# A change to a kernel

A Trainium2 kernel in raw Bass. Each change is traced through the code before it is run; then its result is given, and at the end why.

## The inputs

From the reference program:

~~~python
D_MODEL = 1024
BATCH = 1
SEQ = 256
DEPTH = 2
D_A = D_MODEL // 2
HEAD_A = 64
N_HEADS_A = D_A // HEAD_A
LORA_DECAY = 64
LORA_ICLR = 64
LORA_GATE = 128
N_DIR = 2
C_RWKV = 3 * D_A + N_DIR * LORA_DECAY + N_DIR * LORA_ICLR + LORA_GATE
RWKV_SPLITS = [D_A, 2 * D_A, 3 * D_A, 3 * D_A + N_DIR * LORA_DECAY,
               3 * D_A + N_DIR * LORA_DECAY + N_DIR * LORA_ICLR]
DECAY_SCALE = math.exp(-0.5)
GN_EPS = 64e-5
HEAD_B = 64
D_B = D_MODEL // 2
N_HEADS_B = D_B // (2 * HEAD_B)
C_ATTN = 3 * D_B
ALIBI_MAX_EXP = 8.0
Q_BLOCK = 128
N_BRANCH = 2
C_IN = C_RWKV + C_ATTN + N_BRANCH * D_MODEL
D_FF = ((8 * D_MODEL // 3 + 127) // 128) * 128
NORM_EPS = 1e-6
GRID_W = 64
CTX_LEN = 256
N_EVEN = (DEPTH + 1) // 2
N_ODD = DEPTH // 2
HEAD_DIM = 64
ATTN_HEADS = 8
KV_HEADS = 2
GQA_GROUP = ATTN_HEADS // KV_HEADS
WINDOW = 128
ATTN_BLOCK = 128
ROPE_BASE = 10000.0
GMLP_GROUPS = 8
GMLP_DIM = 64
CHUNK = 128
Q_W = ATTN_HEADS * HEAD_DIM
KV_W = KV_HEADS * HEAD_DIM
def setup_inputs(seed=0):
    out = dict(first_inputs(seed))
    for name, value in second_inputs(seed + 1).items():
        if name != "x":
            out[name + "_2"] = value
    return out
def setup_inputs(seed=0):
    import zlib
    import numpy as np
    out = dict(_drawn_inputs(seed))
    spreads = {}
    factors = {'norm_ffn1': 3.026,
     'k_k': 5.515,
     'ln_x_g': 5.241,
     'ln_x_b': 4.5,
     'q_gain': 4.32,
     'k_gain': 4.563,
     'subln_g': 3.882,
     'norm_ffn2': 3.954,
     'ctx_2': 3.808,
     'norm1_g_2': 6.81,
     'norm2_g_2': 35.608,
     'attn_sink_2': 8.0,
     'gmlp_b_s_2': 32.531,
     'pool_scale_2': 30.259}
    for name, (base, spread) in spreads.items():
        noise = np.random.default_rng([zlib.crc32(name.encode()), seed]).standard_normal(out[name].shape)
        drawn = base * np.exp(spread * noise) if base else spread * noise
        out[name] = __import__('jax').numpy.asarray(drawn.astype(out[name].dtype))
    for name, factor in factors.items():
        out[name] = (out[name] * factor).astype(out[name].dtype)
    return out
~~~

## The kernel

This version passes the check below. Parts that the changes do not touch are left out, as marked.

~~~python
import math
from contextlib import ExitStack
import numpy as np
import concourse.bass as bass
from concourse import mybir
F32 = mybir.dt.float32
F32R = mybir.dt.float32r
U32 = mybir.dt.uint32
ALU = mybir.AluOpType
ACT = mybir.ActivationFunctionType
AX = mybir.AxisListType
P = 128
D = 1024
SEQ = 256
NT = SEQ // P
KC = D // P
DEPTH = 2
BANK = 512
DA = D // 2
HA = 64
NHA = DA // HA
# ... lines 22 to 25 left out
D_FF = ((8 * D // 3 + 127) // 128) * 128
NF = D_FF // P
DECAY_SCALE = math.exp(-0.5)
GN_EPS = 64e-5
EPS = 1e-6
# ... lines 31 to 37 left out
PH, NK, TOPK = 8, 128, 16
# ... lines 39 to 42 left out
HEADS = NT * PH
# ... lines 44 to 46 left out
FINE = (0, 1, 2, 4, 6, 8)
# ... lines 48 to 59 left out
    before = [row < col, row > col]
# ... lines 61 to 100 left out
class Ops:
    def __init__(self, nc, eng, vector):
        self.nc, self.eng, self.on_vector = nc, eng, vector
# ... lines 104 to 109 left out
    def mul(self, out, a, b, free=False):
        return self.tt(out, a, b, ALU.mult, free)
    def add(self, out, a, b, free=False):
        return self.tt(out, a, b, ALU.add, free)
    def sub(self, out, a, b, free=False):
        return self.tt(out, a, b, ALU.subtract, free)
    def ts(self, out, a, s1, op0, s2=None, op1=None, free=False):
        self._order(free)
        if op1 is None:
            return self.nc.vector.tensor_scalar(out, a, s1, None, op0)
        return self.nc.vector.tensor_scalar(out, a, s1, s2, op0, op1)
# ... lines 121 to 123 left out
    def dot(self, out, a, b, total, free=False):
# ... lines 125 to 127 left out
    def sum(self, out, a, free=False):
        self._order(free)
        return self.nc.vector.reduce_sum(out, a, AX.X)
# ... lines 131 to 138 left out
    def recip(self, out, a, free=False):
        self._order(free)
        return self.nc.vector.reciprocal(out, a)
    def fn(self, out, a, func, scale=1.0, bias=0.0, total=None, free=False):
        self._order(free)
        kw = {} if total is None else {"accum_out": total}
        return self.nc.scalar.activation(out, a, func, bias=bias, scale=scale, **kw)
class Semaphores:
    def __init__(self, nc, ctx, names):
        self.sets = [{name: ctx.enter_context(nc.semaphore(f"{name}_{half}")) for name in names} for half in range(2)]
        self.now = 0
# ... lines 150 to 155 left out
class Kernel:
    def __init__(self, nc, ctx, sems):
        self.nc, self.ctx = nc, ctx
        self.sem, self.names = Semaphores(nc, ctx, sems), 0
        self.rows = [ctx.enter_context(nc.semaphore(f"row{r}")) for r in range(RING)]
        self.row_uses = [0] * RING
        self.arrived = [ctx.enter_context(nc.semaphore(f"arrived{u}")) for u in range(6)]
        self.fills = [0] * 6
        self.preloaded = False
        self.table, self.place = constant_table()
        self.table_dram = nc.inline_tensor(self.table, name="shape_constants").ap()
        self.C = self.sb("constants", [P, self.table.shape[1]])
        self.X = self.sb("residual", [P, NT, D])
# ... lines 169 to 172 left out
        self.squares = self.sb("square_sums", [P, NT, 2])
        self.junk = self.sb("squares_out", [P, BANK])
        self.raw = self.sb("raw_weights", [P, 2, TILE])
# ... lines 176 to 179 left out
    def begin(self, ctx, at=0):
        base = -(-self.nc.sbuf_base // 32) * 32
# ... lines 182 to 200 left out
        self.sem.now = 1 - self.sem.now
# ... lines 202 to 207 left out
def first_stage(k, a, lam, wts):
    nc = k.nc
    S = k.sem
    with nc.Block() as block:
        @block.sync
# ... lines 213 to 233 stand in the diff
                init = 0.8 - 0.6 * math.exp(-0.3 * l)
                nc.vector.memset(lam[:, l, 0:1], init)
                nc.vector.memset(lam[:, l, 1:2], 1.0 - init)
    k.clear()
def turn_stage(k, jobs):
# ... lines 239 to 241 left out
    with nc.Block() as block:
# ... lines 243 to 251 left out
        def _(dve):
            for n, (sources, dst) in enumerate(jobs):
                if n % 2 == 0:
                    dve.wait_ge(turned, n + 1)
                    nc.vector.tensor_copy(dst, k.bank(n % 8, len(sources), P)).then_inc(copied_v, 1)
        @block.scalar
        def _(act):
            for n, (sources, dst) in enumerate(jobs):
                if n % 2 == 1:
                    act.wait_ge(turned, n + 1)
                    nc.scalar.copy(dst, k.bank(n % 8, len(sources), P)).then_inc(copied_s, 1)
# ... lines 263 to 273 left out
def norm_stage(k, x, gain, out, scale_row=None, shift_row=None, ahead=None, turned_to=None, extra=()):
    nc = k.nc
    loaded, squared, rooted = k.sem["loaded"], k.sem["squared"], k.sem["rooted"]
    group = lambda to, n: to[:, n % 2 * 4:n % 2 * 4 + 4, n // 2 * P:n // 2 * P + P]
    reduced = k.sem["reduced"]
    with ExitStack() as c:
        g = k.sb("gain", [P, D], ctx=c)
        junk = k.sb("junk", [P, D], ctx=c)
        ss = k.sb("square_sums", [P, NT], ctx=c)
        rs = k.sb("root", [P, NT], ctx=c)
# ... lines 284 to 309 left out
                        pe.wait_ge(k.sem["stored"], n // 2 + 1)
# ... lines 311 to 330 left out
                    last.then_inc(k.sem["stored"], 1)
# ... lines 332 to 346 left out
class Split:
    def __init__(self, hi, lo):
        self.hi, self.lo = hi, lo
    def __getitem__(self, at):
        return Split(self.hi[at], self.lo[at])
    def rearrange(self, *a, **kw):
        return Split(self.hi.rearrange(*a, **kw), self.lo.rearrange(*a, **kw))
def split_sb(k, name, shape, ctx, at=(0, 0)):
    both = []
    for half, line in zip(("_hi", "_lo"), at):
# ... lines 357 to 394 left out
class Weights:
    def __init__(self, tiles, pieces, depth=2, start=0):
        self.tiles, self.pieces, self.depth, self.start = tiles, pieces, depth, start
    def place(self, t, u):
        return ((u if self.depth == 2 else t) + self.start) % self.depth
    def sem(self, t, u):
        return self.place(t, u) + (0 if self.depth == 2 else 2)
    def raw(self, k, t, u):
        room = k.raw[:, :, :].rearrange("p a n -> p (a n)")
        n = 2 * TILE // self.depth
        return room[:, self.place(t, u) * n:(self.place(t, u) + 1) * n]
    def load(self, k, sp, t, u):
        for at, shape, src in self.pieces(t):
            n = int(np.prod(shape))
            names = "ab"[:len(shape)]
            dst = self.raw(k, t, u)[:, at:at + n].rearrange(f"p ({' '.join(names)}) -> p {' '.join(names)}",
                                                            **dict(zip(names, shape)))
            sp.dma_start(dst, src).then_inc(k.arrived[self.sem(t, u)], 16)
    def per_tile(self):
        return 16 * len(self.pieces(0))
# ... lines 415 to 426 left out
def row_weights(w, tiles, width, kc=KC, **places):
# ... lines 428 to 445 stand in the diff
    return Weights(kc // step, lambda t: [(0, (step, D), view[:, bass.ds(t * step, step), :])], 4, start)
def half_weights(w, lo, hi):
    view = w.rearrange("(k p) n -> p k n", p=P)
    half = KC // 2
    return Weights((hi - lo) // BANK * 2, lambda t: [(0, (half, BANK), view[:, t % 2 * half:(t % 2 + 1) * half,
                                                                           lo + t // 2 * BANK:lo + (t // 2 + 1) * BANK])])
def preload(k, sp, wts):
    for t in range(min(wts.depth, wts.tiles)):
        wts.load(k, sp, t, t % 2)
    k.preloaded = True
class SideSums:
    BOTH = ((1, 7), (1, 4))
    HALF = KC // 2
    BLOCKS = ([(0, 4), (0, 0), (0, 5), (0, 6), (0, 7), (0, 8), (0, 9), (0, 1), (0, 10), (0, 11), (1, 10), (1, 11)],
              [(1, 0), (0, 2), (1, 1), (1, 2), (0, 3), (1, 3), (1, 4), (1, 5), (1, 6), (1, 7), (1, 8), (1, 9)])
    def __init__(self, k, tiles, bias, sums, ctx_sums, both, which, room):
        self.k, self.tiles, self.biases, self.sums, self.ctx_sums, self.which = k, tiles, bias, sums, ctx_sums, which
        self.both = both
        self.w, self.acc = room
    def load(self, sp, i):
        if i < len(self.which):
            sp.dma_start(self.w[:, i % 2, :], self.tiles[self.which[i]]).then_inc(self.k.sem[f"side_in{i % 2}"], 16)
    def stores(self, i):
        return 16 * sum(1 + (n // 2 in self.both) for n in self.which[i // 2 % 2 * 2:i + 1:4])
    def bias(self, sp, i):
# ... lines 471 to 475 left out
        for who in range(2 if n in self.both else 1):
            sp.dma_start(self.acc[:, u, who], self.biases[n]).then_inc(self.k.sem[f"part_in{u}"], 16)
# ... lines 478 to 509 left out
class NormHead:
    BOUNDS = QUARTERS
    def __init__(self, k, gain, hT, xn, rs):
        self.k, self.gain, self.hT, self.xn, self.rs = k, gain, hT, xn, rs
# ... lines 514 to 519 left out
        act.wait_ge(self.k.sem["reduced"], 1)
        o.fn(self.rs[:, :], self.rs[:, :], ACT.Sqrt).then_inc(self.k.sem["rooted"], 1)
# ... lines 522 to 532 left out
        k, rs = self.k, self.rs
        o.add(rs[:, :], k.squares[:, :, 0], k.squares[:, :, 1])
        o.ts(rs[:, :], rs[:, :], 1.0 / D, ALU.mult, EPS, ALU.add).then_inc(k.sem["reduced"], 1)
        dve.wait_ge(k.sem["rooted"], 1)
# ... lines 537 to 549 left out
    def dve_scale(self, o, j, free):
        o.ts(self.xn[:, j, :], self.k.X[:, j, :], self.rs[:, j:j + 1], ALU.mult, free=free).then_inc(self.k.sem["stored"], 1)
# ... lines 552 to 556 left out
    def turn(self, pe, j):
# ... lines 558 to 560 left out
        pe.wait_ge(k.sem["stored"], j + 1)
# ... lines 562 to 567 left out
    def ready(self, pe, j, kc):
        if kc % 2 == 0:
# ... lines 570 to 577 stand in the diff
        k = self.k
        for j in range(NT):
            last = k.nc.tensor.transpose(self.bank(c)[:, j * P:(j + 1) * P], k.X[:, j, c * P:(c + 1) * P], k.const("ident"))
# ... lines 581 to 595 left out
    def act(self, act, o, cast_piece):
        k = self.k
        for c in range(KC):
            if c in self.BOUNDS:
                cast_piece(self.BOUNDS.index(c))
# ... lines 601 to 612 stand in the diff
            dve.wait_ge(k.sem["copied_s"], c + 1)
# ... lines 614 to 621 stand in the diff
        super().__init__(k, lambda c: columns[:, 1, c:c + 1], hT, xn, rs)
        self.shift = lambda c: columns[:, 0, c:c + 1]
    def whole(self, n):
        return self.k.junk[:, n % 2 * 2 * P:(n % 2 + 1) * 2 * P].rearrange("p (c t) -> p c t", t=P)
    def act_copies(self, act, o, j, n):
# ... lines 627 to 630 left out
        for c, bank, _, _ in self.chunks(j, n):
            last = o.fn(self.whole(n)[:, c % 2, :], bank, ACT.Identity, scale=self.gain(c), bias=self.shift(c), free=True)
        last.then_inc(self.k.sem["copied_s"], 1)
    def dve_lows(self, dve, o, j, n):
        dve.wait_ge(self.k.sem["copied_s"], j * KC // 2 + n + 1)
# ... lines 636 to 648 stand in the diff
    high, low = k.sem["high"], k.sem["low"]
    tiles, per = wts.tiles, wts.per_tile()
    base = [f * 1 for f in k.fills]
# ... lines 652 to 662 left out
    def _(sp):
        for t in range(first, min(depth, tiles)):
            wts.load(k, sp, t, t % 2)
        for last, n in early:
            if last < 0:
                ahead.load(k, sp, n, n % 2)
        for dst, src in extra:
            sp.dma_start(dst, src).then_inc(k.sem["written"], 16)
        def load(t, u, m):
            sp.wait_ge(low, t + (first_pieces - depth))
            wts.load(k, sp, t, u)
# ... lines 674 to 682 left out
        for last, n in early:
# ... lines 684 to 691 left out
    def _(act):
        def part(t, u, m):
            sem = wts.sem(t, u)
            raw = wts.raw(k, t, u)
# ... lines 696 to 701 left out
        def first_piece(n):
            raw, cs = wts.raw(k, 0, 0), pieces(0)[n]
# ... lines 704 to 725 left out
    def _(dve):
        o = Ops(nc, dve, True)
        def part(t, u, m):
            raw = wts.raw(k, t, u)
# ... lines 730 to 761 left out
    k.preloaded = ahead is not None
# ... lines 763 to 775 left out
def linear_stage(k, lhs, wts, width, finish, ahead=None, groups=NT, head=None, extra=(), act_end=None):
# ... lines 777 to 808 left out
        stream(k, block, wts, ahead, size, parts, summed, groups, finish_steps, head=head, extra=extra, act_end=act_end)
    k.clear()
def linear_sum_stage(k, lhsT, kc, wts, finish, ahead=None, side=None, squares=False, extra=()):
# ... lines 812 to 838 left out
                        last.then_inc(k.sem["stored"], 1)
        stream(k, block, wts, ahead, step * D, parts, used, 1, finish_steps, side=side,
               act_end=(lambda act, o: square_pieces(k, act, o, k.sem["stored"])) if squares else None, extra=extra)
    k.clear()
class ContextKV:
    def __init__(self, k, a):
        self.k, self.a = k, a
        quarters = k.raw[:, 1, :].rearrange("p (q n) -> p q n", q=2)
        self.xT = quarters[:, 0].rearrange("p (c t) -> p c t", t=SEQ)
        self.w = quarters[:, 1].rearrange("p (c n) -> p c n", n=2 * KVW)
        self.shift = k.junk[:, 0:2 * KVW]
        self.root = k.squares[:, :, 0]
        self.kv = None
# ... lines 852 to 861 left out
        a, S = self.a, self.k.sem
# ... lines 863 to 866 left out
        for dst, src in loads:
            sp.dma_start(dst, src).then_inc(S["part_in0"], 16)
        self.loaded = 16 * len(loads)
    def pe_columns(self, pe, part):
        k, C = self.k, self.k.const
# ... lines 872 to 889 left out
    def dve_columns(self, dve, o):
# ... lines 891 to 895 left out
        gain = k.gains[:, DEPTH * 3 * KC:(DEPTH * 3 + 1) * KC]
# ... lines 897 to 899 left out
    def dve_scale(self, o):
        k = self.k
        o.mul(self.xT, self.xT, spread(k.folded[:, 0, 1, :], SEQ)).then_inc(k.sem["grown"], 1)
    def act_shift(self, act, o):
        o.copy(self.shift, self.k.bank(6)[:, 0:2 * KVW], free=True).then_inc(self.k.sem["used"], 1)
    def dve_finish(self, dve, o):
        k = self.k
# ... lines 907 to 913 stand in the diff
    size, quarter = KC * BANK, 2 * D
    base = [f * 1 for f in k.fills]
    makes = {t: t - 1 for t in range(1, 9)}
    late_makes = {1: 8, 3: 9, 5: 10, 7: 11}
    with ExitStack() as c:
        room = k.sb("side_weights", [P, 2, SideSums.HALF * BANK], ctx=c), k.sb("side_sums", [P, 2, 2, BANK], ctx=c)
        hT = split_sb(k, "normedT", [P, KC, SEQ], c)
        rs = k.sb("root", [P, NT], ctx=c)
# ... lines 922 to 928 stand in the diff
        place = lambda x, n: x.rearrange("p u n -> p (u n)")[:, (n + 2) % 4 * quarter:((n + 2) % 4 + 1) * quarter]
# ... lines 930 to 934 left out
            return IN - 1 + first + n + 1
# ... lines 936 to 941 stand in the diff
                side.load(sp, 1)
                for dst, src in extra:
                    sp.dma_start(dst, src).then_inc(S["loaded"], 16)
# ... lines 945 to 962 left out
                if extra:
                    sp.wait_ge(S["loaded"], 16 * len(extra))
# ... lines 965 to 1013 left out
            @block.scalar
# ... lines 1015 to 1022 stand in the diff
                    sem = w_in.sem(t, t % 2)
                    act.wait_ge(k.arrived[sem], base[sem] + (t // 2 + 1) * w_in.per_tile())
                    if t >= 2:
                        act.wait_ge(S["summed"], (t - 1) * NT)
                    for n in range(PIECES if t == 1 else 1):
                        early = t == 1 and n < PIECES - 1
                        cs = slice(n * cut, (n + 1) * cut) if t == 1 else slice(0, size)
                        nc.scalar.copy(parts.hi[:, t % 2, cs], w_in.raw(k, t, t % 2)[:, cs]).then_inc(
                            S["second_high" if early else "high"], 1)
                def cast_out(n):
                    sem = w_out.sem(n, n % 2)
                    act.wait_ge(k.arrived[sem], base[sem] + (n // 4 + 1) * w_out.per_tile())
# ... lines 1035 to 1038 left out
                    nc.scalar.copy(place(ring.hi, n), w_out.raw(k, n, n % 2)).then_inc(S["high"], 1)
# ... lines 1040 to 1047 left out
                for t in range(1, IN):
                    cast(t)
                    if t == 1:
                        head.act_root(act, o)
                        act.wait_ge(S["reduced"], 2)
# ... lines 1053 to 1061 left out
                cast_out(2)
                cast_out(3)
# ... lines 1064 to 1073 stand in the diff
                def first_piece(n):
                    cs = fine[n]
                    dve.wait_ge(S["high"], n + 1)
                    nc.vector.tensor_tensor(parts.lo[:, 0, cs], w_in.raw(k, 0, 0)[:, cs], parts.hi[:, 0, cs].bitcast(F32),
# ... lines 1078 to 1128 left out
                for b in range(2 * NT):
                    j, half = b // 2, b % 2
# ... lines 1131 to 1136 stand in the diff
        k.preloaded = ahead is not None
        k.clear()
def prepare(k, hT, rs, wts, p, mu, w0, w2, a0, a2, g2, k_k, k_a, r_k, sig, kk, kd, beta, bonus, lamc, lam_now, t1):
    nc = k.nc
    S = k.sem
# ... lines 1142 to 1144 left out
    r, kx = p[:, :, 0:DA], p[:, :, DA:2 * DA]
    base = [f * 1 for f in k.fills]
    order = (3, 0, 1, 2)
    with ExitStack() as c:
        wl = k.sb("lora_w", [P, 3, DA], ctx=c)
        bias = k.sb("lora_bias", [P, 2, 2, DA], ctx=c)
        per = k.sb("per_channel", [P, 3, DA], ctx=c)
        low = k.sb("low", [P, NT, 3 * P], ctx=c)
        lowT = k.sb("lowT", [P, 3, SEQ], ctx=c)
        nrm = k.sb("norms", [P, NT, NHA], ctx=c)
# ... lines 1155 to 1161 left out
        with nc.Block() as block:
            @block.sync
            def _(sp):
                sp.dma_start(mur, rows(mu)).then_inc(S["loaded"], 16)
                for dst, src in pairs:
                    sp.dma_start(dst, src).then_inc(S["written"], 16)
# ... lines 1168 to 1286 left out
            def _(dve):
# ... lines 1288 to 1303 left out
                def add_bias(dst, what, first):
                    for n in range(4):
                        dve.wait_ge(S["lora_made"], first + n + 1)
                        g, j = n // 2, n % 2
                        o.add(dst[:, g, j, :], k.bank(4 + n), bias[:, what, g, :], free=True).then_inc(S["biased"], 1)
                def keys(g):
                    for j in range(NT):
                        dve.wait_ge(S["squashed"], 2 * g + j + 1)
                        o.stt(kd[:, g, j, :], beta[:, g, j, :], -1.0, per[:, 1, :], ALU.add, ALU.mult, free=True)
# ... lines 1313 to 1318 stand in the diff
                    o.mul(t1[:, j, :], t1[:, j, :], per[:, 2, :])
                    o.sum(bonus[:, j, :], t1[:, j, :].rearrange("p (h n) -> p h n", h=NHA))
# ... lines 1321 to 1327 left out
                dve.wait_ge(S["loaded"], 16)
                for j in range(NT):
                    mix(j, slice(3 * cw, C_RWKV)).then_inc(S["lows_mixed"], 1)
                split(4)
                mix(0, slice(0, 3 * cw))
# ... lines 1333 to 1344 stand in the diff
                o.ts(nrm[:, :, :], nrm[:, :, :], 1e-12, ALU.max)
                o.recip(nrm[:, :, :], nrm[:, :, :])
# ... lines 1347 to 1362 left out
        k.preloaded = False
        k.clear()
def rwkv(k, gain, w_proj, w_rest, proj, mu, w0, w2, a0, a2, g2, k_k, k_a, r_k, row_loads, columns, out, out_b, lamc, lam_now, ahead,
# ... lines 1366 to 1368 left out
    with ExitStack() as c:
        p = proj
        sig = k.sb("decay_sigmoid", [P, 2, NT, DA], ctx=c)
        kk = k.sb("kk", [P, NT, DA], ctx=c)
# ... lines 1373 to 1375 left out
        r, kx, v = (p[:, :, n * DA:(n + 1) * DA] for n in range(3))
        gate = kx
        with ExitStack() as c1:
            hT = split_sb(k, "normedT", [P, KC, SEQ], c1)
            rs = k.sb("root", [P, NT], ctx=c1)
            with ExitStack() as c2:
                extra, act_end = (), None
                if context is not None:
                    cx = k.sb("context", [P, NT, D], ctx=c2)
                    extra, act_end = [(cx[:, :, :], context.a["ctx_2"][0].rearrange("(j p) d -> p j d", p=P))], context.act_squares(cx, 1)
# ... lines 1386 to 1401 left out
class Milestones:
    def __init__(self, names):
        self.names = names
# ... lines 1405 to 1413 left out
class QkNorm:
    HEADS = 2 * NHA
    def __init__(self, k, qk, bonus, v, gate, lamc, rows_, columns, ln, out, c, other):
        self.k, self.qk, self.bonus, self.v, self.gate, self.lamc = k, qk, bonus, v, gate, lamc
        self.rows, self.columns = rows_, columns
        self.gained, self.rest, self.lam, self.gain_col, self.sub_gain = out
        self.ln, self.other = ln, other
        self.lv = k.sb("lambda_vectors", [P, 4, HA], ctx=c)
        self.products = k.sb("lambda_products", [P, 2, HA], ctx=c)
        self.l2 = k.sb("lambda_sums", [P, 2], ctx=c)
        self.cols = k.sb("qk_gains", [P, 2], ctx=c)
        self.ss = k.sb("qk_squares", [P, NT, self.HEADS], ctx=c)
        self.junk = k.sb("qk_squares_out", [P, HA], ctx=c)
        self.loaded = 16 * 8
    def load(self, sp):
        S = self.k.sem
        gain, bias, vectors, sub = self.rows
        loads = [(self.ln[:, 0, :], rows(gain)), (self.ln[:, 1, :], rows(bias)),
                 (self.lv[:, :, :].rearrange("p a n -> p (a n)"), rows(vectors)), (self.sub_gain[:, :], rows(sub))]
        loads += [(self.cols[half * HA:(half + 1) * HA, w:w + 1], self.columns[w].rearrange("a n -> n a"))
                  for w in range(2) for half in range(2)]
        for dst, src in loads:
            sp.dma_start(dst, src).then_inc(S["loaded"], 16)
        sp.wait_ge(S["loaded"], self.loaded)
# ... lines 1438 to 1440 left out
        S = self.k.sem
# ... lines 1442 to 1457 left out
        S = self.k.sem
# ... lines 1459 to 1495 left out
    C = k.const
    A, R, B, K = range(4)
    heads = [2 * q + e for e in range(2) for q in range(NPAIR)]
    cols = [slice(h * HA, h * HA + HA) for h in range(NHA)]
# ... lines 1500 to 1775 left out
    C = k.const
    S = k.sem
# ... lines 1778 to 2035 left out
def way_out(k, oa, ob, gates, w_br, w_mix, ahead, context, kv_out):
    nc = k.nc
    S = k.sem
    tiles = [(w_br[0], 0), (w_br[0], 1), (w_br[1], 0), (w_br[1], 1)] + [(w_mix, t) for t in range(4)]
    step, quarter = 2, 2 * D
    base = [f * 1 for f in k.fills]
# ... lines 2042 to 2050 left out
    with ExitStack() as c:
# ... lines 2052 to 2058 left out
        def raw(t):
            wts, n = tiles[t]
            return wts.raw(k, n, n % 2)
        with nc.Block() as block:
# ... lines 2063 to 2139 left out
            def _(act):
# ... lines 2141 to 2144 left out
                def piece(n):
                    cs = slice(n * BANK, (n + 1) * BANK)
                    nc.scalar.copy(parts.hi[:, 0, cs], raw(0)[:, cs]).then_inc(S["high"], 1)
                def cast(t):
                    wts, n = tiles[t]
                    sem = wts.sem(n, n % 2)
                    act.wait_ge(k.arrived[sem], base[sem] + (t // 4 + 1) * wts.per_tile())
                    if t >= 3:
                        act.wait_ge(*free_after(t - 3))
                    nc.scalar.copy(parts.hi[:, t % 3, :], raw(t)).then_inc(S["high"], 1)
# ... lines 2155 to 2157 left out
                act.wait_ge(k.arrived[sem], base[sem] + w_br[0].per_tile())
# ... lines 2159 to 2168 left out
                    cast(t)
                for n in range(4, 8):
# ... lines 2171 to 2177 stand in the diff
                def low(n):
                    dve.wait_ge(S["copied_s"], n + 1)
# ... lines 2180 to 2228 left out
                for b in range(4):
                    dve.wait_ge(S["summed"], 8 + b + 1)
                    x = columns(k.X, b)
                    o.add(x, x, k.bank(banks[2][b]), free=True).then_inc(S["stored"], 1)
        for wts in list(w_br) + [w_mix]:
            for t in range(wts.tiles):
                k.fills[wts.sem(t, t % 2)] += wts.per_tile()
        k.preloaded = True
        k.clear()
def first_layer(k, l, a, lam_tab, w_first, ahead):
    context = ContextKV(k, a) if l == DEPTH - 1 else None
    def side(which):
        return lambda room: SideSums(k, a["mod_tiles"][l], a["mod_bias_tiles"][l], a["mod_sums"][l], a["ctx_mod_sums"][l],
                                     SideSums.BOTH[l], which, room)
    def gain(n):
        return lambda c: k.gains[:, bass.ds(l * (3 * KC) + (n * KC + c), 1)]
    row = lambda name: a[name][bass.ds(l, 1), :]
    mat = lambda name: a[name][l]
    w_proj = row_weights(mat("w_in"), C_RWKV // WPROJ, WPROJ, start=1)
    w_br = [sum_weights(a["w_branch"][l, br], 4, 2 * br) for br in range(2)]
    w_mix = sum_weights(mat("w_out"), KC)
# ... lines 2250 to 2256 stand in the diff
        flat = lambda name: a[name].rearrange("l h n -> l (h n)")[bass.ds(l, 1), :]
        lamc = k.sb("lambda_constants", [P, 2], ctx=c)
        gates = proj[:, :, C_RWKV + C_ATTN:]
        ob = k.sb("branch_b", [P, NT, DA], ctx=c)
        rwkv(k, gain(1), w_proj, half_weights(mat("w_in"), C_RWKV, C_IN), proj, row("rwkv_mu"),
             [a["decay_w0"][bass.ds(l, 1), g, :] for g in range(2)], a["decay_w2"].rearrange("l g r c -> l (g r) c")[l],
             [a["iclr_a0"][bass.ds(l, 1), g, :] for g in range(2)], a["iclr_a2"].rearrange("l g r c -> l (g r) c")[l],
             mat("gate_g2"), row("k_k"), row("k_a"), flat("r_k"), (row("ln_x_g"), row("ln_x_b"), flat("diff_lambda"), row("subln_g")),
             (row("q_gain"), row("k_gain")), oa, ob, lamc, lam_tab[:, bass.ds(l, 1), :], w_br[0], context)
# ... lines 2266 to 2272 stand in the diff
    for blk in range(first, last):
        half, n = where[l, blk]
# ... lines 2275 to 2279 left out
class RowSums:
    def __init__(self, k, mod, ones):
        self.k, self.ones = k, ones
        self.rows_ = [mod[:, (4 + n) * BANK:(5 + n) * BANK] for n in range(8)]
        self.banks = (0, 1, 2, 3, 7, 0, 2, 3)
# ... lines 2285 to 2304 left out
class WindowRoom:
    def __init__(self, k, a, c):
        self.sink = k.sb("sink", [P, 8], ctx=c)
        self.window = k.sb("window_mask", [P, NT, SEQ], ctx=c)
        self.trig = k.sb("cos_sin", [P, NT, 2, 64], ctx=c)
        self.spatialT = k.sb("spatialT", [P, GROUPS, P], ctx=c)
        self.biasT = k.sb("spatial_biasT", [P, GROUPS], ctx=c)
        turns, seen = window_tables()
        self.loads = [(self.trig[:, :, :, :], k.nc.inline_tensor(turns, name="turn_table").ap()),
                      (self.window[:, :, :], k.nc.inline_tensor(seen, name="window_table").ap()),
                      (self.sink[:, :], rows(a["attn_sink_2"][0:1, :])),
                      (self.spatialT[:, :, :], a["spatialT"]), (self.biasT[:, :], a["spatial_biasT"])]
def window_mix(k, room, pr, kvc, mix, ones, sums):
    nc = k.nc
    C = k.const
    S = k.sem
# ... lines 2321 to 2532 left out
    cs = slice(half * BANK, (half + 1) * BANK)
# ... lines 2534 to 2539 left out
        hT = split_sb(k, "normedT", [P, KC, SEQ], c)
        rs = k.sb("root", [P, NT], ctx=c)
        room = WindowRoom(k, a, c)
# ... lines 2543 to 2545 left out
        extra = [(to[:, blk * BANK:(blk + many) * BANK], a["mod_sums"][half][:, n * BANK:(n + many) * BANK])
                 for to, (blk, half, n, many) in blocks] + room.loads + [(kvc[:, :, :], a["context_kv"])]
# ... lines 2548 to 2555 left out
    def __init__(self, room, w):
        self.room, self.view = room, w.rearrange("(k p) n -> p k n", p=P)
    def load(self, k, sp, which):
        for t in which:
            sp.dma_start(self.room[:, t, :].rearrange("p (k n) -> p k n", k=KC),
                         self.view[:, :, t * 256:(t + 1) * 256]).then_inc(k.arrived[0 if which is self.FIRST else 1], 16)
# ... lines 2562 to 2576 left out
    def __init__(self, k, l, c):
        self.k, self.l = k, l
        self.s = k.sb("key_scores", [P, NT, 2 * PH, P], ctx=c)
        self.w = k.sb("work", [P, 2, SEQ], ctx=c)
        self.v1 = k.sb("key_best", [P, 2, TOPK], ctx=c)
        self.i1 = k.sb("key_index", [P, 2, TOPK], U32, ctx=c)
        self.f1 = k.sb("key_index_f", [P, 2, TOPK], ctx=c)
        self.cand = k.sb("pair_scores", [P, TOPK, TOPK], ctx=c)
        self.best = k.sb("pair_best", [P, HEADS, TOPK], ctx=c)
        self.tot = k.sb("gate_sum", [P, HEADS], ctx=c)
        self.pos = k.sb("pair_pos", [P, TOPK], U32, ctx=c)
        self.hi = k.sb("pair_hi", [P, 2, TOPK], U32, ctx=c)
        self.hf = k.sb("pair_hi_f", [P, 2, TOPK], ctx=c)
        self.hot = k.sb("one_hot", [P, 2, TOPK, TOPK], ctx=c)
        self.pick = k.sb("picked", [P, 2, TOPK], ctx=c)
        self.ids = k.sb("expert_ids", [P, HEADS, TOPK], U32, ctx=c)
# ... lines 2593 to 2604 left out
        for side in range(2):
# ... lines 2606 to 2608 left out
        for side in range(2):
            o.mul(self.hot[:, side], self.hot[:, side], over(self.f1[:, side], TOPK), free=side > 0)
        for side in range(2):
# ... lines 2612 to 2618 left out
    def __init__(self, k, rs, h, i, j, gain, shift=None, added=None):
        self.k, self.rs, self.i, self.j, self.gain, self.shift = k, rs[:, j:j + 1], i, j, gain, shift
        self.h, self.added = h, added
    def act_squares(self, act, o):
        k, j = self.k, self.j
        for half in range(2):
# ... lines 2625 to 2628 left out
        last.then_inc(k.sem["squared"], 1)
    def act_root(self, act, o):
        act.wait_ge(self.k.sem["reduced"], self.i + 1)
        o.fn(self.rs, self.rs, ACT.Sqrt, free=True).then_inc(self.k.sem["rooted"], 1)
    def dve_sums(self, dve, o):
        k, j = self.k, self.j
        dve.wait_ge(k.sem["squared"], self.i + 1)
        o.add(self.rs, k.squares[:, j, 0:1], k.squares[:, j, 1:2], free=True)
        o.ts(self.rs, self.rs, 1.0 / D, ALU.mult, EPS, ALU.add).then_inc(k.sem["reduced"], 1)
    def dve_scale(self, dve, o):
        k, j, h = self.k, self.j, self.h
        dve.wait_ge(k.sem["rooted"], self.i + 1)
        o.recip(self.rs, self.rs, free=True)
        for half in range(2):
# ... lines 2643 to 2646 left out
            last.then_inc(k.sem["stored"], 1)
# ... lines 2648 to 2650 left out
class OutHead:
    NORMS = 0
    SUMS = ((4, 5), (2, 3))
    def __init__(self, k, a, mod, h, choice, wts, scratch):
        self.k, self.a, self.mod, self.wts, self.scratch = k, a, mod, wts, scratch
        self.mix = mod[:, 0:2 * D].rearrange("p (j d) -> p j d", j=NT)
        self.mT = choice.s[:, 1].rearrange("p e n -> p (e n)").rearrange("p (c t) -> p c t", t=SEQ)
        self.gain = h[:, 1, :]
# ... lines 2659 to 2661 left out
        k, wts, j, half = self.k, self.wts, b // 2, b % 2
# ... lines 2663 to 2688 left out
        for half in range(2):
# ... lines 2690 to 2693 left out
    def add(self, dve, o, b):
        k, j, half = self.k, b // 2, b % 2
        dve.wait_ge(k.sem["got"], b + 1)
        gated_residual(k, self.mod[:, 2 * D:3 * D], k.bank(self.SUMS[j][half]), o, j, half, self.scratch).then_inc(k.sem["used"], 1)
# ... lines 2698 to 2701 left out
        o.stt(scales, scales, 1.0, self.gain, ALU.add, ALU.mult, free=True)
# ... lines 2703 to 2708 left out
class PoolHead:
    NORMS = 1
    SUMS = ((0, 1), (2, 3))
    def __init__(self, k, a, mod, h, rs):
        self.k, self.a, self.mod, self.h = k, a, mod, h
        self.means = k.raw[:, 0, 0:4 * BANK].rearrange("p (g s t) -> p g s t", g=4, s=NT)
        self.pw = k.raw[:, 0, 4 * BANK:8 * BANK].rearrange("p (g k e) -> p g k e", g=4, k=2)
        self.pT = k.raw[:, 1, 0:4 * BANK].rearrange("p (c t) -> p c t", t=SEQ)
        self.norm = Norm(k, rs, h, 0, 1, mod[:, D:2 * D], mod[:, 0:D])
    def sp(self, sp):
        k = self.k
        sp.dma_start(self.means, k.nc.inline_tensor(pool_table(), name="window_mean_table").ap()).then_inc(k.sem["part_in0"], 16)
# ... lines 2721 to 2728 left out
                    pe.wait_ge(k.sem["stored"], cc // 4 + 1)
# ... lines 2730 to 2754 left out
    def add(self, dve, o, b):
        k, j, half = self.k, b // 2, b % 2
        cs = slice(half * BANK, (half + 1) * BANK)
        dve.wait_ge(k.sem["got"], b + 1)
        o.add(k.X[:, j, cs], k.X[:, j, cs], k.bank(self.SUMS[j][half]), free=True).then_inc(k.sem["used"], 1)
# ... lines 2760 to 2777 left out
    def __init__(self, k, mod, h, choice, room, head, c):
        self.k, self.h, self.choice, self.room, self.head = k, h, choice, room, head
        self.hT = mod[:, 0:2 * D].rearrange("p (c t) -> p c t", t=SEQ)
        self.qT = k.sb("queriesT", [P, 2, 2, P], ctx=c)
        self.skT = k.sb("sub_keysT", [P, 2, P], ctx=c)
# ... lines 2783 to 2788 left out
        for half in range(2):
            pe.wait_ge(k.sem["stored"], 2 * (self.head.NORMS + j) + half + 1)
# ... lines 2791 to 2876 left out
    def __init__(self, places, total, late):
        self.places, self.of, self.filled, self.before = places, [], [], []
        uses, last, at = [0] * len(places), [None] * len(places), 0
        for g in range(total):
            while g < late.get(at, 0):
                at = (at + 1) % len(places)
            self.of.append(at)
            self.filled.append(uses[at])
            self.before.append(last[at])
            uses[at], last[at], at = uses[at] + 1, g, (at + 1) % len(places)
        self.uses = uses
    def rows(self, g):
        return self.places[self.of[g]]
def peer(k, a, l, mods, ones, h, room, wts=None, out=None):
# ... lines 2891 to 2897 left out
    with ExitStack() as c:
# ... lines 2899 to 3082 left out
        if wts is not None:
            for t in range(wts.tiles):
                k.fills[wts.sem(t, t % 2)] += wts.per_tile()
# ... lines 3086 to 3091 left out
SEMAPHORES = (["loaded", "turned", "copied_v", "copied_s", "squared", "rooted", "reduced", "summed", "drained",
# ... lines 3093 to 3097 left out
                 "y_rooted", "y_shifted", "y_normed", "out_squared", "roped", "gelued", "v_normed", "units_mixed", "rows_made"]
              + ["high", "low", "second_high", "second_low", "hid_turned", "hid_high", "hid_low"] + [f"{e}_lane{g}" for e in ("pe", "act", "dve") for g in range(2)])
# ... lines 3100 to 3106 stand in the diff
            w_pr = row_weights(a["attn_in_w_2"][0], 4, IN_W // 4, start=1)
            w_first.append(w_pr)
            for l in range(DEPTH):
                first_layer(k, l, a, lam, w_first[l], w_first[l + 1])
        with ExitStack() as c:
# ... lines 3112 to 3114 left out
            room = k.sb("query_weights", [P, PH, 2 * D], ctx=c)
# ... lines 3116 to 3118 left out
def kernel(**inputs):
# ... lines 3120 to 3144 left out
    a["mod_sums"] = nc.dram_tensor("mod_sums", (DEPTH, P, 6 * D), F32).ap()
# ... lines 3146 to 3153 left out
~~~

## The check

Each version is built for the chip and then run in the instruction-level simulator with its race detector on. The run must end, and the outputs must be finite and agree with the reference within bounds. A version can fail by a data race, a semaphore race, a deadlock, NaN or inf, wrong values, a read of memory that it has not written, or a refusal by the build. The simulator fills memory that was never written with NaN and refuses most reads of bytes that still belong to an earlier tile.

## Change 1, to the kernel above

~~~diff
--- before.py
+++ after.py
@@ -213,21 +213,18 @@
         def _(sp):
             sp.dma_start(k.cond[:, :], a["cond_columns"]).then_inc(S["got"], 16)
             for j in range(NT):
-                sp.dma_start(k.X[:, j, :], a["x"][0, j * P:(j + 1) * P, :]).then_inc(S[f"part_in{j}"], 16)
+                sp.dma_start(k.X[:, j, :], a["x"][0, j * P:(j + 1) * P, :]).then_inc(S["loaded"], 16)
+            sp.dma_start(k.C[:, 0:BANK], k.table_dram[:, 0:BANK]).then_inc(S["loaded"], 16)
             sp.dma_start(k.gains[:, :], a["gain_columns"]).then_inc(S["loaded"], 16)
-            sp.dma_start(k.C[:, 0:BANK], k.table_dram[:, 0:BANK]).then_inc(S["loaded"], 16)
-            preload(k, sp, wts)
-            sp.wait_ge(S["loaded"], 32)
+            for n in range(wts.ASKED):
+                wts.load_piece(k, sp, n)
+            k.preloaded = True
+            sp.wait_ge(S["loaded"], 64)
         @block.scalar
         def _(act):
             o = Ops(nc, act, False)
             act.wait_ge(S["got"], 16)
             o.fn(k.cond[:, :], k.cond[:, :], ACT.Silu)
-            for j in range(NT):
-                act.wait_ge(S[f"part_in{j}"], 16)
-                for half in range(2):
-                    o.fn(k.junk[:, :], k.X[:, j, half * BANK:(half + 1) * BANK], ACT.Square,
-                         total=k.squares[:, j, half:half + 1])
         @block.vector
         def _(dve):
             for l in range(DEPTH):
@@ -428,18 +425,28 @@
     view = w.rearrange("(k p) n -> p k n", p=P)
     return Weights(tiles, lambda t: [(0, (kc, width), view[:, :, bass.ds(t * width, width)])], **places)
 class PairWeights(Weights):
-    def __init__(self, w, cols, start=0):
+    ASKED = 3
+    def __init__(self, w, cols, start=0, in_pieces=False):
         super().__init__(cols // 256, None, start=start)
+        self.in_pieces = in_pieces
         self.view, self.cols = w.rearrange("(k p) n -> p k n", p=P), cols
     def load(self, k, sp, t, u):
         dst = self.raw(k, t, u).rearrange("p (k h n) -> p k h n", k=KC, h=2)
         for h in range(2):
             sp.dma_start(dst[:, :, h, :], self.view[:, :, bass.ds(t * 256 + h * self.cols, 256)]).then_inc(
                 k.arrived[self.sem(t, u)], 16)
+    def load_piece(self, k, sp, n):
+        dst = self.raw(k, 0, 0).rearrange("p (k h n) -> p k h n", k=KC, h=2)
+        cs = slice(FINE[n], FINE[n + 1])
+        for h in range(2):
+            sp.dma_start(dst[:, cs, h, :], self.view[:, cs, bass.ds(h * self.cols, 256)]).then_inc(
+                k.arrived[self.piece_sem(n)], 16)
+    def piece_sem(self, n):
+        return n + 2 if n < len(FINE) - 2 else self.sem(0, 0)
     def per_tile(self):
         return 32
-def pair_weights(w, cols, start=0):
-    return PairWeights(w, cols, start)
+def pair_weights(w, cols, start=0, in_pieces=False):
+    return PairWeights(w, cols, start, in_pieces)
 def sum_weights(w, kc, start=0):
     view = w.rearrange("(k p) n -> p k n", p=P)
     step = 2
@@ -570,8 +577,8 @@
             pe.wait_ge(self.k.sem["copied_v"], j * KC // 2 + kc // 2 + 1)
 class RawHead:
     BOUNDS = FINE
-    def __init__(self, k, gain, hT, rs):
-        self.k, self.gain, self.hT, self.rs = k, gain, hT, rs
+    def __init__(self, k, gain, hT, rs, left=(2 * NT - 1,)):
+        self.k, self.gain, self.hT, self.rs, self.left = k, gain, hT, rs, left
     def bank(self, c):
         return self.k.bank(4 + c % 4)[:, c // 4 * SEQ:(c // 4 + 1) * SEQ]
     def turn(self, c):
@@ -601,12 +608,11 @@
             act.wait_ge(k.sem["turned"], c + 1)
             o.fn(self.hT.hi[:, c, :], self.bank(c), ACT.Copy, scale=self.gain(c), free=True).then_inc(k.sem["copied_s"], 1)
     def act_root(self, act, o):
+        square_pieces(self.k, act, o, None, which=self.left).then_inc(self.k.sem["squared"], 1)
         act.wait_ge(self.k.sem["reduced"], 1)
         o.fn(self.rs[:, :], self.rs[:, :], ACT.Sqrt).then_inc(self.k.sem["rooted"], 1)
     def dve(self, dve, o, low_piece):
-        k, rs = self.k, self.rs
-        o.add(rs[:, :], k.squares[:, :, 0], k.squares[:, :, 1])
-        o.ts(rs[:, :], rs[:, :], 1.0 / D, ALU.mult, EPS, ALU.add).then_inc(k.sem["reduced"], 1)
+        k = self.k
         for c in range(KC):
             if c in self.BOUNDS:
                 low_piece(self.BOUNDS.index(c))
@@ -614,8 +620,12 @@
             o.stt(self.hT.lo[:, c, :], self.bank(c), self.gain(c), self.hT.hi[:, c, :].bitcast(F32), ALU.mult, ALU.subtract,
                   free=True).then_inc(k.sem["copied_v"], 1)
     def dve_root(self, dve, o):
-        dve.wait_ge(self.k.sem["rooted"], 1)
-        o.recip(self.rs[:, :], self.rs[:, :]).then_inc(self.k.sem["reduced"], 1)
+        k, rs = self.k, self.rs
+        dve.wait_ge(k.sem["squared"], 1)
+        o.add(rs[:, :], k.squares[:, :, 0], k.squares[:, :, 1])
+        o.ts(rs[:, :], rs[:, :], 1.0 / D, ALU.mult, EPS, ALU.add).then_inc(k.sem["reduced"], 1)
+        dve.wait_ge(k.sem["rooted"], 1)
+        o.recip(rs[:, :], rs[:, :]).then_inc(k.sem["reduced"], 1)
         dve.drain()
 class ShiftedHead(NormHead):
     def __init__(self, k, columns, hT, xn, rs):
@@ -636,13 +646,14 @@
         hi, lo = (x[:, 2 * n:2 * n + 2, j * P:(j + 1) * P] for x in (self.hT.hi, self.hT.lo))
         o.copy(hi, self.whole(n), free=True)
         o.sub(lo, self.whole(n), hi.bitcast(F32)).then_inc(self.k.sem["copied_v"], 1)
-def square_pieces(k, act, o, changed, x=None):
+def square_pieces(k, act, o, changed, x=None, which=range(2 * NT)):
     x = k.X if x is None else x
-    for b in range(2 * NT):
+    for b in which:
         if changed is not None:
             act.wait_ge(changed, b + 1)
-        o.fn(k.junk[:, :], x[:, b // 2, b % 2 * BANK:(b % 2 + 1) * BANK], ACT.Square,
+        last = o.fn(k.junk[:, :], x[:, b // 2, b % 2 * BANK:(b % 2 + 1) * BANK], ACT.Square,
              total=k.squares[:, b // 2, b % 2:b % 2 + 1])
+    return last
 def stream(k, block, wts, ahead, size, parts, done, done_per, finish_steps, act_steps=None, side=None, head=None, act_end=None,
            extra=()):
     nc = k.nc
@@ -907,7 +918,7 @@
         dve.wait_ge(k.sem["used"], 1)
         for j in range(NT):
             o.stt(self.kv[:, j, :], k.bank((4, 7)[j])[:, 0:2 * KVW], self.root[:, j:j + 1], self.shift, ALU.mult, ALU.add, free=True)
-def swiglu(k, gain, w_in, w_out, ahead, side_part, extra=()):
+def swiglu(k, gain, w_in, w_out, ahead, side_part, extra=(), left=(2 * NT - 1,), squares=range(2 * NT - 1)):
     nc = k.nc
     S = k.sem
     IN, OUT = w_in.tiles, w_out.tiles
@@ -922,7 +933,7 @@
         actT = split_sb(k, "hiddenT", [P, NF, SEQ], c)
         gated = k.sb("hidden", [P, 4, 256], ctx=c)
         parts = split_sb(k, "weight_parts", [P, 2, size], c)
-        side, head = side_part(room), RawHead(k, gain, hT, rs)
+        side, head = side_part(room), RawHead(k, gain, hT, rs, left)
         first = len(head.BOUNDS) - 1
         fine = [slice(a * BANK, b * BANK) for a, b in zip(head.BOUNDS, head.BOUNDS[1:])]
         cut = size // PIECES
@@ -936,6 +947,10 @@
         with nc.Block() as block:
             @block.sync
             def _(sp):
+                if w_in.in_pieces:
+                    for n in range(w_in.ASKED, len(FINE) - 1):
+                        w_in.load_piece(k, sp, n)
+                    w_in.load(k, sp, 1, 1)
                 side.load(sp, 0)
                 side.bias(sp, 0)
                 side.bias(sp, 2)
@@ -1015,8 +1030,8 @@
             def _(act):
                 o = Ops(nc, act, False)
                 def first_piece(n):
-                    sem = w_in.sem(0, 0)
-                    if n == 0:
+                    sem = w_in.piece_sem(n) if w_in.in_pieces else w_in.sem(0, 0)
+                    if n == 0 or w_in.in_pieces:
                         act.wait_ge(k.arrived[sem], base[sem] + w_in.per_tile())
                     nc.scalar.copy(parts.hi[:, 0, fine[n]], w_in.raw(k, 0, 0)[:, fine[n]]).then_inc(S["high"], 1)
                 def cast(t):
@@ -1064,10 +1079,7 @@
                 hidden_high(IN - 1)
                 for n in range(4, OUT):
                     cast_out(n)
-                for b in range(2 * NT):
-                    act.wait_ge(S["stored"], b + 1)
-                    o.fn(k.junk[:, :], k.X[:, b // 2, b % 2 * BANK:(b % 2 + 1) * BANK], ACT.Square,
-                         total=k.squares[:, b // 2, b % 2:b % 2 + 1])
+                square_pieces(k, act, o, S["stored"], which=squares)
             @block.vector
             def _(dve):
                 o = Ops(nc, dve, True)
@@ -1131,6 +1143,9 @@
                     dve.wait_ge(S["done"], b + 1)
                     x = k.X[:, j, half * BANK:(half + 1) * BANK]
                     o.stt(x, k.bank(acc[b]), 0.5, x, ALU.mult, ALU.add, free=True).then_inc(S["stored"], 1)
+        if w_in.in_pieces:
+            for n in range(len(FINE) - 2):
+                k.fills[w_in.piece_sem(n)] += w_in.per_tile()
         for wts in (w_in, w_out):
             for t in range(wts.tiles):
                 k.fills[wts.sem(t, t % 2)] += wts.per_tile()
@@ -1313,6 +1328,10 @@
                         last = o.stt(kd[:, g, j, :], kd[:, g, j, :], 1.0, kx[:, j, :], ALU.add, ALU.mult)
                         o.mul(beta[:, g, j, :], kk[:, j, :], beta[:, g, j, :], free=True)
                     return last
+                def key_squares(j):
+                    o.mul(kk[:, j, :], kx[:, j, :], per[:, 0, :])
+                    o.mul(t1[:, j, :], kk[:, j, :], kk[:, j, :])
+                    return o.sum(nrm[:, j, :], t1[:, j, :].rearrange("p (h n) -> p h n", h=NHA))
                 def add_bonus(j):
                     o.add(t1[:, j, :], kd[:, 0, j, :], kd[:, 1, j, :])
                     o.mul(t1[:, j, :], t1[:, j, :], r[:, j, :])
@@ -1333,12 +1352,9 @@
                 split(5)
                 mix(1, slice(0, 3 * cw))
                 dve.wait_ge(S["written"], 16 * len(pairs))
-                for j in range(NT):
-                    o.mul(kk[:, j, :], kx[:, j, :], per[:, 0, :])
-                    o.mul(t1[:, j, :], kk[:, j, :], kk[:, j, :])
-                    last = o.sum(nrm[:, j, :], t1[:, j, :].rearrange("p (h n) -> p h n", h=NHA))
-                last.then_inc(S["kk_summed"], 1)
+                key_squares(0)
                 split(6)
+                key_squares(1).then_inc(S["kk_summed"], 1)
                 add_bias(beta, 1, 0)
                 split(7)
                 dve.wait_ge(S["rooted"], 1)
@@ -2171,7 +2187,7 @@
                     copy(n)
                 cast(6)
                 cast(7)
-                square_pieces(k, act, o, S["stored"])
+                square_pieces(k, act, o, S["stored"], which=range(2 * NT - 1))
             @block.vector
             def _(dve):
                 o = Ops(nc, dve, True)
@@ -2250,7 +2266,7 @@
     w_up = pair_weights(mat("ffn2_in"), D_FF)
     after = lambda w: 2 * (1 + w.start) % 4
     swiglu(k, gain(0), w_first, sum_weights(mat("ffn1_out"), NF, after(w_first)), w_proj, side(range(0, 12)),
-           [(k.C[:, BANK:], k.table_dram[:, BANK:])] if l == 0 else ())
+           [(k.C[:, BANK:], k.table_dram[:, BANK:])] if l == 0 else (), range(2 * NT) if l == 0 else (2 * NT - 1,))
     with ExitStack() as c:
         proj = k.sb("projected", [P, NT, C_IN], ctx=c)
         oa = k.sb("branch_a", [P, NT, DA], ctx=c)
@@ -2266,7 +2282,8 @@
         if context is not None:
             context.kv = k.sb("context_kv", [P, NT, 2 * KVW], ctx=c)
         way_out(k, oa, ob, gates, w_br, w_mix, w_up, context, a["context_kv"])
-    swiglu(k, gain(2), w_up, sum_weights(mat("ffn2_out"), NF, after(w_up)), ahead, side(range(12, 24)))
+    swiglu(k, gain(2), w_up, sum_weights(mat("ffn2_out"), NF, after(w_up)), ahead, side(range(12, 24)),
+           squares=range(2 * NT - 1) if l < DEPTH - 1 else range(2 * NT))
 def sum_runs(l, first, last):
     where = {lb: (half, n) for half, blocks in enumerate(SideSums.BLOCKS) for n, lb in enumerate(blocks)}
     out = []
@@ -3100,7 +3117,7 @@
 def build(nc, a, out):
     with ExitStack() as ctx:
         k = Kernel(nc, ctx, SEMAPHORES)
-        w_first = [pair_weights(a["ffn1_in"][l], D_FF, l) for l in range(DEPTH)]
+        w_first = [pair_weights(a["ffn1_in"][l], D_FF, l, in_pieces=l == 0) for l in range(DEPTH)]
         with ExitStack() as c:
             lam = k.sb("lambda_table", [P, DEPTH, 2], ctx=c)
             first_stage(k, a, lam, w_first[0])
~~~

### Trace

1. The diff in order.
   - `first_stage`: the X loads move from `part_in{j}` to `loaded`, and the wait becomes 64. ACT loses the squares and their waits. `preload` becomes three `load_piece` calls.
   - `PairWeights`: adds `load_piece`, `piece_sem` and `ASKED`; semaphores `arrived[...]`, buffer `k.raw`.
   - `RawHead`: adds `left`; the square sums move from `dve` to `dve_root`; a new `squared` increment in `act_root`.
   - `square_pieces`: adds `which` and a return value; buffers `k.junk`, `k.squares`.
   - `swiglu`: SP issues pieces 3 and 4 and tile 1; `first_piece` waits per piece; the ending squares take `squares`; `k.fills` gets the piece counts.
   - `prepare`: `key_squares(j)` is split around `split(6)`.
   - `way_out`: squares only pieces 0 to 2. `first_layer`: passes the new arguments. `build`: `in_pieces=l == 0`.

2. `first_stage` counts. `loaded` receives x twice (32), the constants (16) and the gains (16), so 64, which equals `sp.wait_ge(S["loaded"], 64)`. `cond` still uses `got`, which ACT awaits. The removed `part_in` waits went with the squares that needed them, and X has landed before SP ends the block. This closes.

3. Piece shapes. FINE is (0, 1, 2, 4, 6, 8), so there are five pieces. Piece n covers k-chunks FINE[n]..FINE[n+1], each chunk 2 x 256 = 512 columns. `fine` is `slice(a * BANK, b * BANK)`, so piece 0 is columns 0..512 and piece 4 is 3072..4096. The destination and the later cast agree. Both halves h are loaded, so each piece makes two increments of 16, which is 32.

4. Piece semaphores. `return n + 2 if n < len(FINE) - 2 else self.sem(0, 0)`: pieces 0, 1, 2, 3 use `arrived[2]`, `[3]`, `[4]`, `[5]`; piece 4 uses `sem(0, 0)` = (0 + 0) % 2 = 0. `first_piece` waits for `base[sem] + w_in.per_tile()` = 0 + 32 on each, and each receives 32. Tile 1 uses `arrived[1]`: 32 against 0 + (1 // 2 + 1) * 32 = 32. Tile 2 uses `arrived[0]`: (2 // 2 + 1) * 32 = 64, met by piece 4 plus tile 2. The w_in side closes.

5. Who else uses `arrived[2..5]`? `sum_weights` builds a depth 4 `Weights`, whose `sem` is `self.place(t, u) + 2`. In layer 0, `start` is `2 * (1 + 0) % 4` = 2, so w_out tile 0 uses place 2 and `arrived[4]`, tile 1 `arrived[5]`, tile 2 `arrived[2]`, tile 3 `arrived[3]`. These are exactly the semaphores that pieces 2, 3, 0 and 1 raise. Is the piece count included in the wait of `cast_out`?

6. `cast_out` holds `act.wait_ge(k.arrived[sem], base[sem] + (n // 4 + 1) * w_out.per_tile())`. w_out's `per_tile()` is 16 * 1 = 16. `base = [f * 1 for f in k.fills]` is taken at the top of `swiglu`, when `fills` is all zeros in layer 0: `load_piece` adds nothing to it, and `k.fills[w_in.piece_sem(n)] += w_in.per_tile()` runs after the block is written. The diff changes neither the base line nor this wait. So `base[4]` is 0 and n = 0 waits for 16, while piece 2 alone put 32 there, and ACT itself had already waited for that 32 in `first_piece(2)`.

7. The remaining trips. n = 4 waits `arrived[4]` >= 32, again met by the piece alone. n = 8 waits for 48, met by 32 + 16 once tile 0 has landed, while tile 8 itself would bring the count to 80. Every cast of w_out runs two loads early in this count, for all 11 tiles (NF / 2 = 11).

8. Is the cast ordered behind its DMA by some other printed line? w_out tile 0 goes to quarter 2 of `k.raw`, the place where w_in tile 9 (odd, place 1) stood. SP may load it only after that tile is split, and then ACT reads `w_out.raw(k, 0, 0)`. The sole printed wait that names the DMA's completion is the one in step 6. Lines 1035 to 1038 between that wait and the copy are left out, but the visible protocol has ACT learn of arrival through `arrived` alone. The Trainium skill, on DMA engines, states that the ordering a kernel author has is the completion semaphore's full increment. Here that increment for w_out is never required, so the DMA write into the quarter and the ACT read are unordered.

9. Is it rather a semaphore fault? The wait of 16 is already satisfied by increments that ACT itself saw complete, so the wait itself is harmless; what is missing is the order between two accesses of the same SBUF bytes. On a kind schedule the data may have landed, which leaves values right, yet no edge exists.

10. Square hand-over. `act_root` squares `left`, raises `squared` to 1, then waits for `reduced` 1. `dve_root` waits for `squared` 1, raises `reduced`, waits for `rooted`, then raises `reduced` to 2, which matches `act.wait_ge(S["reduced"], 2)`. No cycle shows in these lines. For layer 0, `left` is `range(4)`, so every square sum is written before it is read. Later stages leave piece 3 to the next head's default `left` (3,); the last swiglu passes `range(4)`. Which head `rwkv` builds is in left-out lines; its printed tiles `hT` and `rs` fit `RawHead`.

11. `prepare`: `key_squares(0)` and `(1)` write disjoint rows j of `kk`, `t1` and `nrm`, and `kk_summed` is raised by the second, in DVE order after the first. The waits keep their counts. This closes.

12. Weighing. The shared `arrived[2..5]` semaphores with an unadjusted `base` are certain on every schedule: the layer 0 w_out casts have no edge from their loads. It is met in the first `swiglu`, well before anything that hangs on the left-out lines of step 10. The forecast is that the race detector reports the ACT cast of `raw_weights` against the w_out DMA.

Verdict before the run: it fails with a data race (chance of passing: 5 in 100).

### Result

The version failed with a data race.

~~~text
RaceCondition: Single-core race (core 0)
READ(raw_weights_9) without proper synchronization with prior op WRITE(raw_weights_9) that updates arrived4 to 48, but this READ only waited on arrived4 >= 32. The prior op is SDMA packets on HWDGE queue of SP (qSPDynamicHW) engines 0,1,2,3,4,5,6,7,8,9,10,11,12,13,14,15 (#57 on engine 0).
Prior Instruction I-160 :  SP DMACopy wait:S[low_1]>=14 out=[dt.float32@raw_weights_9_set+4096:[[8192, 128], [1024, 2], [1, 1024]]] in=[dt.float32@ffn1_out_set:[[1024, 128], [131072, 2], [1, 1024]]] queue=qSPDynamicHW mode=Copy oob_is_err=True cce_op=AluOpType.bypass single_packet=False ant_dge_precooked=True  update:S[arrived4]+=16
Current Instruction I-1269 : ACT TensorCopy wait:S[summed_1]>=20 out=[dt.float32r@weight_parts_hi_21_set+4096:[[8192, 128], [1, 2048]]] in=[dt.float32@raw_weights_9_set+4096:[[8192, 128], [1, 2048]]]  update:S[high_1]++1
~~~

## Trying a fix

Steps 5 to 8 found this: `arrived4` reaches 48 only with w_out tile 0, and `cast_out(0)` asks for 16. The 32 in the message is the wait of `first_piece(2)`, the highest count that ACT had seen. The pieces must enter `base` for `arrived[2]` to `arrived[5]`.

~~~diff
--- before.py
+++ after.py
@@ -924,4 +924,7 @@
     IN, OUT = w_in.tiles, w_out.tiles
     size, quarter = KC * BANK, 2 * D
+    if w_in.in_pieces:
+        for n in range(len(FINE) - 2):
+            k.fills[w_in.piece_sem(n)] += w_in.per_tile()
     base = [f * 1 for f in k.fills]
     makes = {t: t - 1 for t in range(1, 9)}
@@ -1033,5 +1036,5 @@
                     sem = w_in.piece_sem(n) if w_in.in_pieces else w_in.sem(0, 0)
                     if n == 0 or w_in.in_pieces:
-                        act.wait_ge(k.arrived[sem], base[sem] + w_in.per_tile())
+                        act.wait_ge(k.arrived[sem], base[sem] + (w_in.per_tile() if sem < 2 else 0))
                     nc.scalar.copy(parts.hi[:, 0, fine[n]], w_in.raw(k, 0, 0)[:, fine[n]]).then_inc(S["high"], 1)
                 def cast(t):
@@ -1144,7 +1147,4 @@
                     x = k.X[:, j, half * BANK:(half + 1) * BANK]
                     o.stt(x, k.bank(acc[b]), 0.5, x, ALU.mult, ALU.add, free=True).then_inc(S["stored"], 1)
-        if w_in.in_pieces:
-            for n in range(len(FINE) - 2):
-                k.fills[w_in.piece_sem(n)] += w_in.per_tile()
         for wts in (w_in, w_out):
             for t in range(wts.tiles):
~~~

`base[2]` to `base[5]` become 32 in layer 0, so pieces 0 to 3 still wait for 32, piece 4 for 32 on `arrived[0]`, and w_out tiles 0, 4 and 8 for 48, 64 and 80. The final fills are unchanged. The remaining risk is a second fault hidden by the first, in the moved square sums or in `kk_summed` now raised after `split(6)`, where the partner lines are left out. Chance of passing: 84 in 100.

The patched version passed the check.

The run confirms that the patch closes the race and hides no second fault that this check finds; the patched version was not run on a chip. It cures the fault: each `cast_out` wait again includes its own load. It takes back no part of the change and adds no other wait. The order of `key_squares(1)` and `split(6)`, and the moved square sums, passed as they stood.

## Why change 1 failed

A wait on a shared semaphore orders a reader behind a load only if its count cannot be reached without that load's full increment, so it must include every other increment that may land first. The Trainium skill's DMA page states that only the full increment means that the data has landed. Before the change, only w_out raised `arrived[2]` to `arrived[5]` in this stage, so a wait of `base[sem]` plus 16 for each load of w_out on that semaphore, up to and including the tile's own, was exact. A chip could also read stale weights, as nothing else orders the DMA before the copy (not run).

The trace in hindsight. The forecast before the first run was right. Steps 5 and 6 decided it: the shared semaphores, then the base and the wait that leave the pieces out. Step 8 rested partly on left-out lines after the wait in `cast_out`; the message settles that nothing there orders the load. The load's wait `low_1` >= 14 also fits the w_in tile 9 of step 8, as 5 pieces plus tiles 1 to 9. Step 10 left open which head `rwkv` builds; the race does not depend on it, and the patched version passed with those lines as they were.

To carry over. When a change makes new loads raise a semaphore that another stream already counts, recompute every wait of that stream from the new starting count. Check when the saved base is copied relative to where the new increments are booked.
